# A change to a kernel

A Trainium2 kernel in Tile for eight cores. Each change is traced through the code before it is run; then its result is given, and at the end why.

## The inputs

From the reference program:

~~~python
D_MODEL = 1024
BATCH = 1
SEQ = 256
DEPTH = 1
EPS = 1e-5
NEG_INF = -1e30
A_HEADS = 8
A_HEAD_DIM = 64
A_WIDTH = A_HEADS * A_HEAD_DIM
A_PATTERNS = ((128, 1), (512, 4), (2048, 16))
A_QBLOCK = 64
B_HEADS = 8
B_NOPE = 64
B_ROPE = 32
B_V = 64
B_WIDTH = B_HEADS * B_V
Q_LORA = 256
KV_LORA = 128
ROPE_THETA = 10000.0
B_QBLOCK = 128
OFF_QA = 0
OFF_KA = OFF_QA + A_WIDTH
OFF_VA = OFF_KA + A_WIDTH
OFF_CQ = OFF_VA + A_WIDTH
OFF_CKV = OFF_CQ + Q_LORA
OFF_KR = OFF_CKV + KV_LORA
OFF_GA = OFF_KR + B_ROPE
OFF_GB = OFF_GA + D_MODEL
IN_COLS = OFF_GB + D_MODEL
N_EXPERTS = 32
TOP_K = 4
D_EXPERT = D_MODEL
SWIGLU_LIMIT = 7.0
SWIGLU_ALPHA = 1.702
MOE_BLOCK = 256
kernel_name = "hybrid_dilated_mla_moe_encoder"
_drawn_inputs = setup_float32
def setup_float32(seed: int = 0) -> dict:
    key = jax.random.key(0)
    ks = jax.random.split(key, 20)
    n = jax.random.normal
    f = jnp.float32
    return {
        "x": n(ks[0], (BATCH, SEQ, D_MODEL), f),
        "norm1_g": 1.0 + 0.02 * n(ks[1], (DEPTH, D_MODEL), f),
        "w_in": n(ks[2], (DEPTH, D_MODEL, IN_COLS), f) * D_MODEL ** -0.5,
        "q_a_norm_g": 1.0 + 0.02 * n(ks[3], (DEPTH, Q_LORA), f),
        "kv_a_norm_g": 1.0 + 0.02 * n(ks[4], (DEPTH, KV_LORA), f),
        "w_uq": n(ks[5], (DEPTH, Q_LORA, B_HEADS, B_NOPE + B_ROPE), f) * Q_LORA ** -0.5,
        "w_uk": n(ks[6], (DEPTH, KV_LORA, B_HEADS, B_NOPE), f) * KV_LORA ** -0.5,
        "w_uv": n(ks[7], (DEPTH, KV_LORA, B_HEADS, B_V), f) * KV_LORA ** -0.5,
        "w_a_out": n(ks[8], (DEPTH, A_WIDTH, D_MODEL), f) * A_WIDTH ** -0.5,
        "w_b_out": n(ks[9], (DEPTH, B_WIDTH, D_MODEL), f) * B_WIDTH ** -0.5,
        "w_o": n(ks[10], (DEPTH, D_MODEL, D_MODEL), f) * D_MODEL ** -0.5,
        "norm2_g": 1.0 + 0.02 * n(ks[11], (DEPTH, D_MODEL), f),
        "w_router": n(ks[12], (DEPTH, D_MODEL, N_EXPERTS), f) * D_MODEL ** -0.5,
        "b_router": 0.01 * n(ks[13], (DEPTH, N_EXPERTS), f),
        "w_gate_up": n(ks[14], (DEPTH, N_EXPERTS, D_MODEL, 2 * D_EXPERT), f) * D_MODEL ** -0.5,
        "b_gate_up": 0.02 * n(ks[15], (DEPTH, N_EXPERTS, 2 * D_EXPERT), f),
        "w_down": n(ks[16], (DEPTH, N_EXPERTS, D_EXPERT, D_MODEL), f) * D_EXPERT ** -0.5,
        "b_down": 0.02 * n(ks[17], (DEPTH, N_EXPERTS, D_MODEL), f),
        "final_g": 1.0 + 0.02 * n(ks[18], (D_MODEL,), f),
    }
def setup_float32(seed=0):
    import zlib
    import numpy as np
    out = dict(_drawn_inputs(seed))
    spreads = {}
    factors = {'q_a_norm_g': 8.0,
     'kv_a_norm_g': 5.21,
     'b_gate_up': 5.153,
     'b_down': 24.136,
     'final_g': 24.584,
     'norm2_g': 3.252,
     'b_router': 4.075}
    for name, (base, spread) in spreads.items():
        noise = np.random.default_rng([zlib.crc32(name.encode()), seed]).standard_normal(out[name].shape)
        drawn = base * np.exp(spread * noise) if base else spread * noise
        out[name] = __import__('jax').numpy.asarray(drawn.astype(out[name].dtype))
    for name, factor in factors.items():
        out[name] = (out[name] * factor).astype(out[name].dtype)
    return out
def setup_inputs():
    return {k: jnp.asarray(v).astype(jnp.bfloat16) for k, v in setup_float32(0).items()}
~~~

## The kernel

This version passes the check below. Lines that stand in the diff are not repeated here, as marked.

~~~python
import numpy as np
import ml_dtypes
import concourse.bass as bass
from concourse import mybir
BF = mybir.dt.bfloat16
F32 = mybir.dt.float32
ALU = mybir.AluOpType
ACTF = mybir.ActivationFunctionType
AX = mybir.AxisListType
G = [list(range(8))]
EPS = 1e-5
CAP = 64
NA = 12
NB = 6
OFF_CQ, OFF_GA, OFF_GB = 1536, 1952, 2976
S8 = ("core_a", "core_b", "hbm")
def input_shard_spec():
    return {
        "w_uq": (None, None, S8, None),
        "w_uk": (None, None, S8, None),
        "w_uv": (None, None, S8, None),
        "w_a_out": (None, None, S8),
        "w_b_out": (None, None, S8),
        "w_o": (None, None, S8),
        "w_router": (None, S8, None),
        "w_gate_up": (None, S8, None, None),
        "b_gate_up": (None, S8, None),
        "w_down": (None, S8, None, None),
        "b_down": (None, S8, None),
    }
# ... lines 31 to 48 stand in the diff
        bias = np.where(cnt > 0, -8.0 * slope * d, -8e30)
        bias = bias.reshape(2, 128, 256).transpose(1, 0, 2).reshape(128, 512)
# ... lines 51 to 57 stand in the diff
    return (
        cb.astype(ml_dtypes.bfloat16),
        np.stack(core).astype(ml_dtypes.bfloat16),
        pair.astype(np.float32),
        cs.astype(np.float32),
    )
def kernel(tc, ins, outs):
    nc = tc.nc
    out = outs[0]
    cb_np, core_np, pair_np, cs_np = _consts()
    cb_d = nc.inline_tensor(cb_np, name="cb_const")
    core_d = nc.inline_tensor(core_np, name="core_const")
    pair_d = nc.inline_tensor(pair_np, name="pair_const")
    cs_d = nc.inline_tensor(cs_np, name="cs_const")
    pid = nc.sync.partition_id()
    from contextlib import ExitStack
# ... lines 74 to 81 stand in the diff
            return psum.tile(shape, dt, name=name, tag="ps")
        x = ins["x"][0]
        w_in = ins["w_in"][0]
# ... lines 85 to 149 stand in the diff
            wt = wp.tile([128, 8, 512], BF, name="wt", tag="wt")
            if kind == "d":
                src = ins["w_down"][0, e, :, idx * 512:(idx + 1) * 512]
            else:
                off = (0 if kind == "g" else 1024) + idx * 512
                src = ins["w_gate_up"][0, e, :, off:off + 512]
            d = nc.sync.dma_start(out=wt[:], in_=src.rearrange("(k p) f -> p k f", p=128))
            if len(prev) >= 2:
                tc.add_manual_dep(d.ins, prev[-2].ins.name, mybir.DependencyInfo(mybir.DependencyClass.Sync, mybir.DependencyReason.DATA), reason="stream depth")
            prev.append(d)
            chunks[(e, kind, idx)] = wt
# ... lines 161 to 181 stand in the diff
            for k in range(8):
# ... lines 183 to 286 stand in the diff
            nc.vector.reciprocal(l[:], l[:])
            for t in range(2):
                nc.vector.tensor_scalar(p[:, t, :], p[:, t, :], l[:, t:t + 1], None, ALU.mult)
            pp = ps([128, 2, 256], F32, name="pp")
            for t in range(2):
                for j in range(2):
                    nc.tensor.transpose(pp[:, j, t * 128:(t + 1) * 128], p[:, t, j * 128:(j + 1) * 128], identf[:])
            pT = front.tile([128, 2, 256], F32, name=f"pT{which}", tag="pT")
            nc.scalar.copy(pT[:], pp[:])
            for j in range(2):
                nc.tensor.matmul(po[which * 64:which * 64 + 64, :], vab[:, which, j, :], pT[:, j, :], start=(j == 0), stop=(j == 1))
        sa = ps([128, 2, 256], name="sa")
        for t in range(2):
            nc.tensor.matmul(sa[:, t, :], qka[:, 0, t * 128:(t + 1) * 128], qka[:, 1, :], start=True, stop=False)
            nc.tensor.matmul(sa[:, t, :], ident, abias[:, t, :], start=False, stop=True)
        attend(0, sa, 0.125)
        sb = ps([128, 2, 256], name="sb")
        for t in range(2):
            nc.tensor.matmul(sb[:, t, :], qkb[0:96, 0, t * 128:(t + 1) * 128], qkb[0:96, 1, :], start=True, stop=True)
        attend(1, sb, 96.0 ** -0.5)
        osb = front.tile([128, 2, 256], BF, name="osb")
        split((osb[:, 0], osb[:, 1]), po[:])
        def gather(dst, src, pat, n=16):
            with tc.collective(replica_groups=G, shared_outs=[dst[:]], sems=1) as cc:
                (r,) = cc.sems
                inc = cc.remote_dma_broadcast_einops(dst[:], src[:], remote_sem=r, repeat=pat)
                cc.wait_inc(r, inc, acquire=[dst[:]])
        ev_o = front.tile([128, 8, 512], BF, name="ev_o")
        gather(ev_o, osb[:].rearrange("p v n -> p (v n)"), "R p f -> S p R f")
        pgt = ps([128, 2, 256], name="pgt")
        for j in range(2):
            proj(pgt[:, j, :], lambda k: wg[:, k, j, :])
        tg = front.tile([128, 2, 256], F32, name="tg")
        nc.vector.tensor_tensor(tg[:], pgt[:], R1b, ALU.mult)
        nc.scalar.activation(tg[:], tg[:], ACTF.Tanh, scale=0.5)
        py = [ps([128, 256], name=f"py{j}") for j in range(2)]
        for n in range(16):
            v, h = divmod(n, 8)
            for j in range(2):
                nc.tensor.matmul(py[j][:], wao[j * 64:j * 64 + 64, h, :], ev_o[j * 64:j * 64 + 64, h, v * 256:(v + 1) * 256], start=(n == 0), stop=(n == 15))
        mt = front.tile([128, 2, 256], F32, name="mt")
        for j in range(2):
            nc.vector.scalar_tensor_tensor(mt[:, j], tg[:, j], 1.0, py[j][:], ALU.add, ALU.mult)
        ms = front.tile([128, 256], F32, name="ms")
        nc.vector.tensor_tensor(ms[:], mt[:, 0, :], mt[:, 1, :], ALU.add)
        mrg = front.tile([128, 2, 256], BF, name="mrg")
        split((mrg[:, 0], mrg[:, 1]), ms[:])
        ev_m = front.tile([128, 8, 512], BF, name="ev_m", tag="t8")
        gather(ev_m, mrg[:].rearrange("p v n -> p (v n)"), "R p f -> S p R f")
        xcT = front.tile([128, 256], F32, name="xcT")
        pxt = ps([128, 256], BF, name="pxt")
        for t in range(2):
            nc.tensor.transpose(pxt[:, t * 128:(t + 1) * 128], xc[:, t, :], ident)
        nc.vector.tensor_copy(xcT[:], pxt[:])
        wrg = front.tile([128, 32], F32, name="wrg")
        nc.vector.tensor_scalar(wrg[:], wr[:], g2c[:], None, ALU.mult)
        px1 = ps([128, 256], name="px1")
        for n in range(16):
            v, k = divmod(n, 8)
            nc.tensor.matmul(px1[:], wo[:, k, :], ev_m[:, k, v * 256:(v + 1) * 256], start=(n == 0), stop=(n == 15))
        x1T = front.tile([128, 256], F32, name="x1T")
        nc.vector.scalar_tensor_tensor(x1T[:], px1[:], 0.5, xcT[:], ALU.mult, ALU.add)
        px2 = ps([128, 2, 128], name="px2")
        for t in range(2):
            nc.tensor.transpose(px2[:, t, :], x1T[:, t * 128:(t + 1) * 128], identf[:])
        pay = front.tile([128, 194], F32, name="pay")
        pf = pay[:, 128:194].rearrange("p (t l) -> p t l", t=2)
        for t in range(2):
            nc.scalar.activation(hT[:, 0, t, 0:128], px2[:, t, :], ACTF.Square, accum_out=pf[:, t, 32:33])
        nc.vector.tensor_copy(pay[:, 0:128].bitcast(BF), px2[:].rearrange("p t c -> p (t c)"))
        prt = ps([128, 2, 32], name="prt")
# ... lines 358 to 363 stand in the diff
        L = pool.tile([128, 2, 33], F32, name="L")
# ... lines 365 to 371 stand in the diff
        ex = pool.tile([128, 2, 32], F32, name="ex")
        sm = pool.tile([128, 2], F32, name="sm")
        for t in range(2):
            nc.vector.scalar_tensor_tensor(lg[:, t, :], L[:, t, 0:32], rs2[:, t:t + 1], brt[:], ALU.mult, ALU.add)
            nc.vector.max(top[:, t, :], lg[:, t, :])
        nc.vector.tensor_scalar(nv0[:].unsqueeze(2), top[:, :, 0:1], -1.0, None, ALU.mult)
        for t in range(2):
            nc.scalar.activation(ex[:, t, :], lg[:, t, :], ACTF.Exp, bias=nv0[:, t:t + 1])
            nc.vector.scalar_tensor_tensor(ex[:, t, :], lg[:, t, :], top[:, t, 3:4], ex[:, t, :], ALU.is_ge, ALU.mult, accum_out=sm[:, t:t + 1])
        nc.vector.reciprocal(sm[:], sm[:])
        exm = pool.tile([128, 2, 8, 4], F32, name="exm")
        ohb = onehot.unsqueeze(2).to_broadcast([128, 8, 4])
        for t in range(2):
            nc.vector.tensor_tensor(exm[:, t], ex[:, t, :].rearrange("p (r e) -> p r e", e=4), ohb, ALU.mult)
        el = pool.tile([128, 2, 4], F32, name="el")
        nc.vector.tensor_reduce(el[:], exm[:].rearrange("p t r e -> p t e r"), AX.X, ALU.add)
        mk = pool.tile([128, 2, 4], BF, name="mk")
        nc.vector.tensor_scalar(mk[:], el[:], 0.0, None, ALU.is_gt)
        gl = pool.tile([128, 2, 4], BF, name="gl")
        for t in range(2):
            nc.vector.tensor_scalar(gl[:, t, :], el[:, t, :], sm[:, t:t + 1], None, ALU.mult)
        pcs = ps([128, 2, 4], name="pcs")
        nc.tensor.matmul(pcs[:, 0, :], upper, mk[:, 0, :], start=True, stop=True)
        nc.tensor.matmul(pcs[:, 1, :], ones, mk[:, 0, :], start=True, stop=False)
        nc.tensor.matmul(pcs[:, 1, :], upper, mk[:, 1, :], start=False, stop=True)
        pos = pool.tile([128, 2, 4], F32, name="pos")
        nc.vector.tensor_tensor(pos[:], pcs[:], mk[:], ALU.mult)
        sel = pool.tile([128, 8, CAP], BF, name="sel")
        nc.vector.tensor_tensor(sel[:], iota1.unsqueeze(1).to_broadcast([128, 8, CAP]), pos[:].rearrange("p t e -> p (t e)").unsqueeze(2).to_broadcast([128, 8, CAP]), ALU.is_equal)
# ... lines 401 to 419 stand in the diff
        wpool2 = st.enter_context(tc.sbuf_pool(name="wts2", bufs=NB, reuse_waits="tile"))
        for i, o in enumerate(order[NA:]):
            stream(wpool2 if i < NB else wpool, *o)
        xg = late.tile([128, 8, 4 * CAP], BF, name="xg")
        for b in range(4):
            pg = ps([128, 2, 256], name="pg")
            for j in range(2):
# ... lines 427 to 437 stand in the diff
                pgu = ps([128, 2, 4, CAP], name="pgu")
                for j, kind in enumerate("gu"):
                    w = chunks[(e, kind, hf)]
                    for f in range(4):
                        for k in range(8):
                            nc.tensor.matmul(pgu[:, j, f, :], w[:, k, f * 128:(f + 1) * 128], xg[:, k, e * CAP:(e + 1) * CAP], start=(k == 0), stop=(k == 7))
                gu = work.tile([128, 2, 4, CAP], F32, name="gu")
                bb = bgu[:, e, :].rearrange("p (j h f) -> p j h f", j=2, h=2)[:, :, hf, :].unsqueeze(3).to_broadcast([128, 2, 4, CAP])
                nc.vector.tensor_tensor(gu[:], pgu[:], bb, ALU.add)
                th = work.tile([128, 4 * CAP], F32, name="th")
                gg = gu[:, 0].rearrange("p f s -> p (f s)")
                uu = gu[:, 1].rearrange("p f s -> p (f s)")
                nc.vector.tensor_scalar(gg, gg, 7.0, None, ALU.min)
                nc.scalar.activation(th[:], gg, ACTF.Tanh, scale=0.851)
# ... lines 452 to 481 stand in the diff
        pfs = ps([128, 1], name="pfs")
        nc.tensor.matmul(pfs[:], pair[:], fss[:], start=True, stop=True)
        frs = pool.tile([128, 1], F32, name="frs")
        nc.vector.tensor_scalar(frs[:], pfs[:], 1.0 / 1024, EPS, ALU.mult, ALU.add)
        nc.gpsimd.tensor_tensor(frs[:], frs[:], mhalf[:, 0:1], ALU.pow)
        fo = late.tile([128, 256], BF, name="fo")
# ... lines 488 to 495 stand in the diff
~~~

## The check

Each version is built for the chip and then run in the instruction-level simulator with its race detector on. The run must end, and the outputs must be finite and agree with the reference within bounds. A version can fail by a data race, a semaphore race, a deadlock, NaN or inf, wrong values, a read of memory that it has not written, or a refusal by the build. The simulator fills memory that was never written with NaN and refuses most reads of bytes that still belong to an earlier tile. Tile gives a tile its slot at its first write; tiles of one tag take their slots in the order in which the code first writes them, while other ready work may be reordered; a deadlock over slots is found when the kernel is built.

## Change 1, to the kernel above

~~~diff
--- before.py
+++ after.py
@@ -31,18 +31,15 @@
 def _consts():
     p = np.arange(128)
     i = np.arange(256)
-    ident = np.eye(128)
     upper = (p[:, None] <= p[None, :]).astype(np.float64)
     ones = np.ones((128, 128))
     iota1 = np.broadcast_to(np.arange(1, CAP + 1), (128, CAP))
     d = np.abs(i[:, None] - i[None, :])
     cnt = (d <= 64).astype(int) + (d % 4 == 0) + (d % 16 == 0)
     cmul = cnt.reshape(2, 128, 256).transpose(1, 0, 2).reshape(128, 512)
-    s0 = np.zeros((128, 64))
-    for k in range(128):
-        s0[k, k % 16] = 1
-        s0[k, 32 + 16 + k % 16] = 1
-    cb = np.concatenate([ident, upper, ones, iota1, cmul, s0], axis=1)
+    wide = np.zeros((128, 196))
+    wide[p, 67 + 4 * (p % 16)] = 1
+    cb = np.concatenate([upper, ones, iota1, wide, cmul], axis=1)
     core = []
     for c in range(8):
         slope = 2.0 ** (-(c + 1.0))
@@ -51,7 +48,7 @@
         oh = np.zeros((128, 8))
         oh[:, c] = 1
         core.append(np.concatenate([bias, oh], axis=1))
-    pair = (p[:, None] % 32 == p[None, :] % 32).astype(np.float64)
+    pair = (p[:, None] // 4 == p[None, :] // 4).astype(np.float64)
     inv = 10000.0 ** (-np.arange(0, 32, 2, dtype=np.float64) / 32)
     ang = inv[:, None] * i[None, :]
     cs = np.concatenate([np.tile(np.cos(ang), (2, 1)), np.tile(np.sin(ang), (2, 1))], axis=1)
@@ -74,8 +71,9 @@
     st = ExitStack()
     with st:
         pool = st.enter_context(tc.sbuf_pool(name="keep", bufs=1))
-        psum = st.enter_context(tc.psum_pool(name="ps", bufs=8))
         wpool = st.enter_context(tc.sbuf_pool(name="wts", bufs=NA))
+        pp_ = tc.psum_pool(name="ps", bufs=8)
+        psum = pp_.__enter__()
         fp = tc.sbuf_pool(name="front", bufs=1)
         front = fp.__enter__()
         def ps(shape, dt=F32, name="pst"):
@@ -85,65 +83,69 @@
         xs = front.tile([128, 2, 1024], BF, name="xs")
         for t in range(2):
             nc.sync.dma_start(out=xs[:, t, :], in_=x[t * 128:(t + 1) * 128, :])
-        g1 = front.tile([128, 8], BF, name="g1")
-        nc.scalar.dma_start(out=g1[:], in_=ins["norm1_g"][0].rearrange("(k p) -> p k", p=128), allow_slow_non_contiguous=True)
+        vr = front.tile([19, 128], BF, name="vr")
+        for o, n, v in ((0, 8, ins["norm1_g"][0]), (8, 8, ins["norm2_g"][0]), (16, 2, ins["q_a_norm_g"][0]), (18, 1, ins["kv_a_norm_g"][0])):
+            nc.scalar.dma_start(out=vr[o:o + n, :], in_=v.rearrange("(k p) -> k p", p=128))
+        identf = front.tile([128, 128], F32, name="identf")
+        nc.gpsimd.memset(identf[:], 1.0)
+        nc.gpsimd.affine_select(out=identf[:], in_=identf[:], compare_op=ALU.is_equal, fill=0.0, base=0, pattern=[[-1, 128]], channel_multiplier=1)
+        identt = pool.tile([128, 128], BF, name="identt")
+        nc.gpsimd.tensor_copy(identt[:], identf[:])
+        ident = identt[:]
+        onesf = front.tile([128, 128], F32, name="onesf")
+        nc.vector.memset(onesf[:], 1.0)
+        mhalf = pool.tile([128, 4], F32, name="mhalf")
+        nc.vector.memset(mhalf[:], -0.5)
+        wqk = front.tile([128, 8, 2, 96], BF, name="wqk")
+        for j in range(2):
+            nc.sync.dma_start(out=wqk[:, :, j, 0:64], in_=w_in[:, bass.ds(pid * 64 + 512 * j, 64)].rearrange("(k p) c -> p k c", p=128))
+        wl = front.tile([128, 8, 416], BF, name="wl")
+        nc.sync.dma_start(out=wl[:], in_=w_in[:, OFF_CQ:OFF_CQ + 416].rearrange("(k p) c -> p k c", p=128))
         cb = pool.tile([128, cb_np.shape[1]], BF, name="cb")
         nc.scalar.dma_start(out=cb[:], in_=cb_d[:, :])
-        ident = cb[:, 0:128]
-        upper = cb[:, 128:256]
-        ones = cb[:, 256:384]
-        iota1 = cb[:, 384:384 + CAP]
-        cmul = cb[:, 448:960].rearrange("p (t j) -> p t j", t=2)
-        s0 = cb[:, 960:992]
-        s1 = cb[:, 992:1024]
-        wl = front.tile([128, 8, 416], BF, name="wl")
-        nc.sync.dma_start(out=wl[:], in_=w_in[:, OFF_CQ:OFF_CQ + 416].rearrange("(k p) c -> p k c", p=128))
-        wqkv = front.tile([128, 8, 3, 64], BF, name="wqkv")
-        for j in range(3):
-            nc.sync.dma_start(out=wqkv[:, :, j, :], in_=w_in[:, bass.ds(pid * 64 + 512 * j, 64)].rearrange("(k p) c -> p k c", p=128))
-        core = pool.tile([128, 520], BF, name="core")
-        nc.sync.dma_start(out=core[:], in_=core_d[bass.ds(pid, 1), :, :].rearrange("o p c -> (o p) c"))
-        abias = core[:, 0:512].rearrange("p (t j) -> p t j", t=2)
-        onehot = core[:, 512:520]
+        upper = cb[:, 0:128]
+        ones = cb[:, 128:256]
+        iota1 = cb[:, 256:256 + CAP]
+        wide = cb[:, 320:516]
+        cmul = cb[:, 516:1028].rearrange("p (t j) -> p t j", t=2)
         csn = front.tile([128, 512], F32, name="csn")
         nc.scalar.dma_start(out=csn[64:96, :], in_=cs_d[:, :])
-        gq = front.tile([128, 2], BF, name="gq")
-        nc.scalar.dma_start(out=gq[:], in_=ins["q_a_norm_g"][0].rearrange("(k p) -> p k", p=128), allow_slow_non_contiguous=True)
-        gkv = front.tile([128, 1], BF, name="gkv")
-        nc.scalar.dma_start(out=gkv[:], in_=ins["kv_a_norm_g"][0].rearrange("(p o) -> p o", o=1))
         wuq = front.tile([128, 2, 96], BF, name="wuq")
         nc.scalar.dma_start(out=wuq[:], in_=ins["w_uq"][0].rearrange("(k p) h e -> p k (h e)", p=128))
         wuk = front.tile([128, 64], BF, name="wuk")
         nc.scalar.dma_start(out=wuk[:], in_=ins["w_uk"][0].rearrange("p h e -> p (h e)"))
         wuv = front.tile([128, 64], BF, name="wuv")
         nc.scalar.dma_start(out=wuv[:], in_=ins["w_uv"][0].rearrange("p h e -> p (h e)"))
+        core = pool.tile([128, 520], BF, name="core")
+        nc.sync.dma_start(out=core[:], in_=core_d[bass.ds(pid, 1), :, :].rearrange("o p c -> (o p) c"))
+        abias = core[:, 0:512].rearrange("p (t j) -> p t j", t=2)
+        onehot = core[:, 512:520]
+        wv = front.tile([128, 8, 64], BF, name="wv")
+        nc.sync.dma_start(out=wv[:], in_=w_in[:, bass.ds(pid * 64 + 1024, 64)].rearrange("(k p) c -> p k c", p=128))
         wg = front.tile([128, 8, 2, 128], BF, name="wg")
         for j, off in enumerate((OFF_GA, OFF_GB)):
             nc.sync.dma_start(out=wg[:, :, j, :], in_=w_in[:, bass.ds(pid * 128 + off, 128)].rearrange("(k p) c -> p k c", p=128))
         wao = front.tile([128, 8, 128], BF, name="wao")
         nc.sync.dma_start(out=wao[0:64], in_=ins["w_a_out"][0].rearrange("(h e) c -> e h c", e=64))
         nc.sync.dma_start(out=wao[64:128], in_=ins["w_b_out"][0].rearrange("(h e) c -> e h c", e=64))
+        xc = front.tile([128, 2, 128], BF, name="xc")
+        nc.sync.dma_start(out=xc[:], in_=x[:, bass.ds(pid * 128, 128)].rearrange("(t p) c -> p t c", p=128))
         wo = front.tile([128, 8, 128], BF, name="wo")
         nc.sync.dma_start(out=wo[:], in_=ins["w_o"][0].rearrange("(k p) c -> p k c", p=128))
-        xc = front.tile([128, 2, 128], BF, name="xc")
-        nc.sync.dma_start(out=xc[:], in_=x[:, bass.ds(pid * 128, 128)].rearrange("(t p) c -> p t c", p=128))
         wr = front.tile([128, 32], BF, name="wr")
-        nc.sync.dma_start(out=wr[:], in_=ins["w_router"][0])
+        nc.scalar.dma_start(out=wr[:], in_=ins["w_router"][0])
         g2c = front.tile([128, 1], BF, name="g2c")
         nc.sync.dma_start(out=g2c[:], in_=ins["norm2_g"][0, bass.ds(pid * 128, 128)].rearrange("(p o) -> p o", o=1))
-        g2 = pool.tile([128, 8], BF, name="g2")
-        nc.sync.dma_start(out=g2[:], in_=ins["norm2_g"][0].rearrange("(k p) -> p k", p=128), allow_slow_non_contiguous=True)
         brt = front.tile([128, 32], BF, name="brt")
-        nc.sync.dma_start(out=brt[:], in_=ins["b_router"][0:1, :].to_broadcast([128, 32]))
-        bgu = pool.tile([128, 4, 16], BF, name="bgu")
-        nc.sync.dma_start(out=bgu[:], in_=ins["b_gate_up"][0].rearrange("e (k p) -> p e k", p=128), allow_slow_non_contiguous=True)
+        nc.scalar.dma_start(out=brt[:], in_=ins["b_router"][0:1, :].to_broadcast([128, 32]))
+        bgr = front.tile([64, 128], BF, name="bgr")
+        nc.scalar.dma_start(out=bgr[:], in_=ins["b_gate_up"][0].rearrange("e (k p) -> (e k) p", p=128))
         bdn = pool.tile([4, 1024], BF, name="bdn")
-        nc.sync.dma_start(out=bdn[:], in_=ins["b_down"][0])
+        nc.scalar.dma_start(out=bdn[:], in_=ins["b_down"][0])
         pair = pool.tile([128, 128], F32, name="pair")
-        nc.sync.dma_start(out=pair[:], in_=pair_d[:, :])
+        nc.scalar.dma_start(out=pair[:], in_=pair_d[:, :])
         fgb = pool.tile([128, 256], BF, name="fgb")
-        for q in range(4):
-            nc.sync.dma_start(out=fgb[q * 32:(q + 1) * 32, :], in_=ins["final_g"][q * 256:(q + 1) * 256].unsqueeze(0).to_broadcast([32, 256]))
+        nc.scalar.dma_start(out=fgb[:].rearrange("(a q) c -> a q c", q=4), in_=ins["final_g"].rearrange("(q c) -> q c", q=4).unsqueeze(0).to_broadcast([32, 4, 256]))
         prev = []
         chunks = {}
         def stream(wp, e, kind, idx):
@@ -161,21 +163,18 @@
         order = [(e, k, i) for e in range(4) for (k, i) in (("g", 0), ("u", 0), ("g", 1), ("u", 1), ("d", 0), ("d", 1))]
         for o in order[:NA]:
             stream(wpool, *o)
-        mhalf = pool.tile([128, 2], F32, name="mhalf")
-        nc.vector.memset(mhalf[:], -0.5)
-        epst = pool.tile([128, 1], F32, name="epst")
-        nc.vector.memset(epst[:], EPS)
-        wsw = front.tile([128, 8, 32], BF, name="wsw")
-        nc.vector.tensor_scalar(wsw[:, :, 0:16], wl[:, :, 400:416], -1.0, None, ALU.mult)
-        nc.vector.tensor_copy(wsw[:, :, 16:32], wl[:, :, 384:400])
-        wuqs = front.tile([128, 2, 32], BF, name="wuqs")
-        nc.vector.tensor_scalar(wuqs[:, :, 0:16], wuq[:, :, 80:96], -1.0, None, ALU.mult)
-        nc.vector.tensor_copy(wuqs[:, :, 16:32], wuq[:, :, 64:80])
+        pvc = ps([128, 19], BF, name="pvc")
+        nc.tensor.transpose(pvc[:], vr[:], ident[0:19, 0:19])
+        vc = pool.tile([128, 19], F32, name="vc")
+        nc.vector.tensor_copy(vc[:], pvc[:])
+        g2 = vc[:, 8:16]
         ssq = front.tile([128, 2], F32, name="ssq")
         xj = front.tile([128, 2, 1024], BF, name="xj")
         hT32 = front.tile([128, 8, 256], F32, name="hT32", tag="t8")
         hT = front.tile([128, 2, 8, 256], BF, name="hT")
-        g1b = g1[:].unsqueeze(2).to_broadcast([128, 8, 128])
+        g1b = vc[:, 0:8].unsqueeze(2).to_broadcast([128, 8, 128])
+        for t in range(2):
+            nc.scalar.activation(xj[:, t, :], xs[:, t, :], ACTF.Square, accum_out=ssq[:, t:t + 1])
         for t in range(2):
             c = slice(t * 128, (t + 1) * 128)
             pt = ps([128, 8, 128], BF, name="pt")
@@ -183,104 +182,119 @@
                 nc.tensor.transpose(pt[:, k, :], xs[:, t, k * 128:(k + 1) * 128], ident)
             nc.vector.tensor_tensor(hT32[:, :, c], pt[:], g1b, ALU.mult)
             nc.scalar.copy(hT[:, 0, :, c], hT32[:, :, c])
-            nc.vector.tensor_tensor(hT[:, 1, :, c], hT32[:, :, c], hT[:, 0, :, c], ALU.subtract)
-        for t in range(2):
-            nc.scalar.activation(xj[:, t, :], xs[:, t, :], ACTF.Square, accum_out=ssq[:, t:t + 1])
+            eng = nc.gpsimd if t else nc.vector
+            eng.tensor_tensor(hT[:, 1, :, c], hT32[:, :, c], hT[:, 0, :, c], ALU.subtract)
+        e1 = front.tile([128, 2], F32, name="e1")
         rs1 = front.tile([128, 2], F32, name="rs1")
-        nc.vector.tensor_scalar(rs1[:], ssq[:], 1.0 / 1024, EPS, ALU.mult, ALU.add)
-        nc.gpsimd.tensor_tensor(rs1[:], rs1[:], mhalf[:], ALU.pow)
-        identf = front.tile([128, 128], F32, name="identf")
-        nc.gpsimd.tensor_copy(identf[:], ident)
-        onesf = front.tile([128, 128], F32, name="onesf")
-        nc.gpsimd.memset(onesf[:], 1.0)
+        nc.vector.tensor_scalar(e1[:], ssq[:], 1.0 / 1024, EPS, ALU.mult, ALU.add)
+        nc.gpsimd.tensor_tensor(rs1[:], e1[:], mhalf[:, 0:2], ALU.pow)
+        nc.vector.tensor_scalar(e1[:], e1[:], EPS, None, ALU.mult)
         diag = front.tile([128, 2, 128], F32, name="diag")
         for t in range(2):
             nc.vector.tensor_scalar(diag[:, t, :], identf[:], rs1[:, t:t + 1], None, ALU.mult)
-        def proj(dst, lhs, n=8):
+        for j in range(1):
+            nc.vector.tensor_copy(wqk[:, :, 0, 64:96], wl[:, :, 384:416])
+            nc.vector.tensor_scalar(wqk[:, :, 1, 64:80], wl[:, :, 400:416], -1.0, None, ALU.mult)
+            nc.vector.tensor_copy(wqk[:, :, 1, 80:96], wl[:, :, 384:400])
+        wuqs = front.tile([128, 2, 32], BF, name="wuqs")
+        nc.vector.tensor_scalar(wuqs[:, :, 0:16], wuq[:, :, 80:96], -1.0, None, ALU.mult)
+        nc.vector.tensor_copy(wuqs[:, :, 16:32], wuq[:, :, 64:80])
+        def proj(dst, lhs):
             for v in range(2):
-                for k in range(n):
-                    nc.tensor.matmul(dst, lhs(k), hT[:, v, k, :], start=(v == 0 and k == 0), stop=(v == 1 and k == n - 1))
+                for k in range(8):
+                    nc.tensor.matmul(dst, lhs(k), hT[:, v, k, :], start=(v == 0 and k == 0), stop=(v == 1 and k == 7))
         def split(dst, src):
             nc.scalar.copy(dst[0], src)
             nc.vector.tensor_tensor(dst[1], src, dst[0], ALU.subtract)
-        pcq = ps([128, 2, 256], name="pcq")
-        for m in range(2):
-            proj(pcq[:, m, :], lambda k: wl[:, k, m * 128:(m + 1) * 128])
-        pckv = ps([128, 256], name="pckv")
-        proj(pckv[:], lambda k: wl[:, k, 256:384])
+        plat = [ps([128, 256], name=f"plat{m}") for m in range(3)]
+        for m in range(3):
+            proj(plat[m][:], lambda k: wl[:, k, m * 128:(m + 1) * 128])
+        sq = front.tile([128, 3, 256], F32, name="sq")
+        cnh = [front.tile([128, 3, 256], BF, name=f"cnh{v}") for v in range(2)]
+        for m in range(3):
+            gv = vc[:, 16 + m:17 + m]
+            nc.scalar.activation(cnh[0][:, m, :], plat[m][:], ACTF.Copy, scale=gv)
+            nc.vector.scalar_tensor_tensor(cnh[1][:, m, :], plat[m][:], gv, cnh[0][:, m, :], ALU.mult, ALU.subtract)
+            nc.scalar.activation(sq[:, m, :], plat[m][:], ACTF.Square)
         pR = ps([128, 256], name="pR")
         nc.tensor.matmul(pR[:], onesf[:], diag[:].rearrange("p t j -> p (t j)"), start=True, stop=True)
         R1 = front.tile([128, 256], F32, name="R1")
         nc.scalar.copy(R1[:], pR[:])
         R1b = R1[:].unsqueeze(1).to_broadcast([128, 2, 256])
-        pqk = ps([128, 2, 256], name="pqk")
-        pqks = ps([128, 2, 256], name="pqks")
-        proj(pqk[64:96, 1, :], lambda k: wl[:, k, 384:416])
-        proj(pqks[64:96, 1, :], lambda k: wsw[:, k, :])
-        zc = front.tile([128, 3, 256], F32, name="zc")
-        nc.vector.tensor_tensor(zc[:, 0:2, :], pcq[:], R1b, ALU.mult)
-        nc.vector.tensor_tensor(zc[:, 2, :], pckv[:], R1[:], ALU.mult)
-        sq = front.tile([128, 3, 256], F32, name="sq", tag="sq")
-        nc.scalar.activation(sq[:], zc[:], ACTF.Square)
-        pss = ps([128, 2, 256], name="pss")
-        for m in range(2):
-            nc.tensor.matmul(pss[:, 0, :], onesf[:], sq[:, m, :], start=(m == 0), stop=(m == 1))
-        nc.tensor.matmul(pss[:, 1, :], onesf[:], sq[:, 2, :], start=True, stop=True)
-        lnr = front.tile([128, 2, 256], F32, name="lnr")
-        nc.scalar.activation(lnr[:, 0, :], pss[:, 0, :], ACTF.Ln, bias=epst[:], scale=1.0 / 256)
-        nc.scalar.activation(lnr[:, 1, :], pss[:, 1, :], ACTF.Ln, bias=epst[:], scale=1.0 / 128)
-        nc.scalar.activation(lnr[:], lnr[:], ACTF.Exp, scale=-0.5)
-        cn = front.tile([128, 3, 256], F32, name="cn", tag="sq")
-        for m in range(2):
-            nc.vector.scalar_tensor_tensor(cn[:, m, :], zc[:, m, :], gq[:, m:m + 1], lnr[:, 0, :], ALU.mult, ALU.mult)
-        nc.vector.scalar_tensor_tensor(cn[:, 2, :], zc[:, 2, :], gkv[:], lnr[:, 1, :], ALU.mult, ALU.mult)
-        cnh = [front.tile([128, 3, 256], BF, name=f"cnh{v}") for v in range(2)]
-        split((cnh[0][:], cnh[1][:]), cn[:])
-        pqka = ps([64, 2, 256], name="pqka")
+        cs1 = front.tile([128, 2, 256], F32, name="cs1")
+        csv = csn[64:96, :].rearrange("p (s n) -> p s n", s=2)
+        nc.gpsimd.tensor_tensor(cs1[64:96], csv, R1[64:96].unsqueeze(1).to_broadcast([32, 2, 256]), ALU.mult)
+        pa = [ps([96, 256], name=f"pa{j}") for j in range(2)]
         for j in range(2):
-            proj(pqka[:, j, :], lambda k: wqkv[:, k, j, :])
+            proj(pa[j][:], lambda k: wqk[:, k, j, :])
         qka = front.tile([64, 2, 256], F32, name="qka")
-        nc.vector.tensor_tensor(qka[:], pqka[:], R1[0:64].unsqueeze(1).to_broadcast([64, 2, 256]), ALU.mult)
-        pv = ps([128, 2, 2, 64], name="pv")
-        for t in range(2):
+        for j in range(2):
+            nc.vector.tensor_tensor(qka[:, j, :], pa[j][0:64], R1[0:64], ALU.mult)
+        qkb = front.tile([128, 2, 256], F32, name="qkb")
+        r1 = front.tile([128, 2, 256], F32, name="r1")
+        r2 = front.tile([128, 2, 256], F32, name="r2")
+        nc.vector.tensor_tensor(r1[64:96, 1], pa[0][64:96], cs1[64:96, 0], ALU.mult)
+        nc.vector.tensor_tensor(r2[64:96, 1], pa[1][64:96], cs1[64:96, 1], ALU.mult)
+        nc.gpsimd.tensor_tensor(qkb[64:96, 1], r1[64:96, 1], r2[64:96, 1], ALU.add)
+        pst = ps([128, 2, 2], name="pstat")
+        for t in range(2):
+            c = slice(t * 128, (t + 1) * 128)
+            for m in range(2):
+                nc.tensor.matmul(pst[:, 0, t:t + 1], sq[:, m, c], onesf[:, 0:1], start=(m == 0), stop=(m == 1))
+            nc.tensor.matmul(pst[:, 1, t:t + 1], sq[:, 2, c], onesf[:, 0:1], start=True, stop=True)
+        rsl = front.tile([128, 2, 2], F32, name="rsl")
+        nc.vector.scalar_tensor_tensor(rsl[:, 0, :], pst[:, 0, :], 1.0 / 256, e1[:], ALU.mult, ALU.add)
+        nc.vector.scalar_tensor_tensor(rsl[:, 1, :], pst[:, 1, :], 1.0 / 128, e1[:], ALU.mult, ALU.add)
+        nc.gpsimd.tensor_tensor(rsl[:].rearrange("p a t -> p (a t)"), rsl[:].rearrange("p a t -> p (a t)"), mhalf[:], ALU.pow)
+        diag2 = front.tile([128, 2, 128], F32, name="diag2")
+        for t in range(2):
+            nc.vector.tensor_scalar(diag2[:, t, :], identf[:], rsl[:, 1, t:t + 1], None, ALU.mult)
+        scq = front.tile([128, 2], F32, name="scq")
+        nc.vector.tensor_scalar(scq[:], rsl[:, 0, :], 96.0 ** -0.5, None, ALU.mult)
+        pqk = ps([128, 256], name="pqk")
+        for n in range(4):
+            v, k = divmod(n, 2)
+            nc.tensor.matmul(pqk[0:96, :], wuq[:, k, :], cnh[v][:, k, :], start=(n == 0), stop=(n == 3))
+        pqs = ps([128, 256], name="pqs")
+        for n in range(4):
+            v, k = divmod(n, 2)
+            nc.tensor.matmul(pqs[64:96, :], wuqs[:, k, :], cnh[v][:, k, :], start=(n == 0), stop=(n == 3))
+        pkn = ps([64, 256], name="pkn")
+        for v in range(2):
+            nc.tensor.matmul(pkn[:], wuk[:], cnh[v][:, 2, :], start=(v == 0), stop=(v == 1))
+        pR2 = ps([64, 256], name="pR2")
+        nc.tensor.matmul(pR2[:], onesf[:, 0:64], diag2[:].rearrange("p t j -> p (t j)"), start=True, stop=True)
+        R2 = front.tile([64, 256], F32, name="R2")
+        nc.scalar.copy(R2[:], pR2[:])
+        nc.scalar.copy(qkb[0:64, 0, :], pqk[0:64, :])
+        nc.vector.tensor_tensor(r1[64:96, 0], pqk[64:96], csv[:, 0], ALU.mult)
+        nc.vector.tensor_tensor(r2[64:96, 0], pqs[64:96], csv[:, 1], ALU.mult)
+        nc.gpsimd.tensor_tensor(qkb[64:96, 0], r1[64:96, 0], r2[64:96, 0], ALU.add)
+        nc.vector.tensor_tensor(qkb[0:64, 1, :], pkn[:], R2[:], ALU.mult)
+        vab = front.tile([128, 2, 2, 64], F32, name="vab")
+        pv = [ps([128, 2, 64], name=f"pv{w}") for w in range(2)]
+        for t in range(2):
+            c = slice(t * 128, (t + 1) * 128)
             for v in range(2):
                 for k in range(8):
-                    nc.tensor.matmul(pv[:, 0, t, :], hT[:, v, k, t * 128:(t + 1) * 128], wqkv[:, k, 2, :], start=(v == 0 and k == 0), stop=(v == 1 and k == 7))
-        for n in range(4):
-            v, k = divmod(n, 2)
-            nc.tensor.matmul(pqk[0:96, 0, :], wuq[:, k, :], cnh[v][:, k, :], start=(n == 0), stop=(n == 3))
-        for n in range(4):
-            v, k = divmod(n, 2)
-            nc.tensor.matmul(pqks[64:96, 0, :], wuqs[:, k, :], cnh[v][:, k, :], start=(n == 0), stop=(n == 3))
-        for v in range(2):
-            nc.tensor.matmul(pqk[0:64, 1, :], wuk[:], cnh[v][:, 2, :], start=(v == 0), stop=(v == 1))
-        for t in range(2):
+                    nc.tensor.matmul(pv[0][:, t, :], hT[:, v, k, c], wv[:, k, :], start=(v == 0 and k == 0), stop=(v == 1 and k == 7))
             for v in range(2):
-                nc.tensor.matmul(pv[:, 1, t, :], cnh[v][:, 2, t * 128:(t + 1) * 128], wuv[:], start=(v == 0), stop=(v == 1))
-        vab = front.tile([128, 2, 2, 64], F32, name="vab")
-        for t in range(2):
-            nc.vector.tensor_scalar(vab[:, 0, t, :], pv[:, 0, t, :], rs1[:, t:t + 1], None, ALU.mult)
-        nc.scalar.copy(vab[:, 1], pv[:, 1])
-        qkb = front.tile([128, 2, 256], F32, name="qkb")
-        nc.scalar.copy(qkb[0:64, :, :], pqk[0:64, :, :])
-        r1 = front.tile([128, 2, 256], F32, name="r1")
-        r2 = front.tile([128, 2, 256], F32, name="r2")
-        cs2 = front.tile([128, 2, 2, 256], F32, name="cs2", tag="xj")
-        nc.gpsimd.tensor_copy(cs2[64:96, :, 0, :], csn[64:96, :].rearrange("p (s n) -> p s n", s=2))
-        nc.vector.tensor_tensor(cs2[64:96, :, 1, :], csn[64:96, :].rearrange("p (s n) -> p s n", s=2), R1[64:96].unsqueeze(1).to_broadcast([32, 2, 256]), ALU.mult)
-        nc.vector.tensor_tensor(r1[64:96], pqk[64:96], cs2[64:96, 0], ALU.mult)
-        nc.vector.tensor_tensor(r2[64:96], pqks[64:96], cs2[64:96, 1], ALU.mult)
-        nc.vector.tensor_tensor(qkb[64:96], r1[64:96], r2[64:96], ALU.add)
+                nc.tensor.matmul(pv[1][:, t, :], cnh[v][:, 2, c], wuv[:], start=(v == 0), stop=(v == 1))
+            nc.scalar.mul(vab[:, 0, t, :], pv[0][:, t, :], rs1[:, t:t + 1])
+            nc.scalar.mul(vab[:, 1, t, :], pv[1][:, t, :], rsl[:, 1, t:t + 1])
         po = ps([128, 256], name="po")
         def attend(which, s, scale):
             nm = front.tile([128, 2], F32, name=f"nm{which}")
             nc.vector.tensor_reduce(nm[:], s[:], AX.X, ALU.max, negate=True)
-            nc.vector.tensor_scalar(nm[:], nm[:], scale, None, ALU.mult)
+            if which:
+                nc.vector.tensor_tensor(nm[:], nm[:], scq[:], ALU.mult)
+            else:
+                nc.vector.tensor_scalar(nm[:], nm[:], scale, None, ALU.mult)
             l = front.tile([128, 2], F32, name=f"l{which}")
             p = front.tile([128, 2, 256], F32, name=f"p{which}", tag="p")
             for t in range(2):
                 if which:
-                    nc.scalar.activation(p[:, t, :], s[:, t, :], ACTF.Exp, bias=nm[:, t:t + 1], scale=scale, accum_out=l[:, t:t + 1])
+                    nc.scalar.activation(p[:, t, :], s[:, t, :], ACTF.Exp, bias=nm[:, t:t + 1], scale=scq[:, t:t + 1], accum_out=l[:, t:t + 1])
                 else:
                     nc.scalar.activation(p[:, t, :], s[:, t, :], ACTF.Exp, bias=nm[:, t:t + 1], scale=scale)
                     nc.vector.scalar_tensor_tensor(p[:, t, :], p[:, t, :], 1.0, cmul[:, t, :], ALU.mult, ALU.mult, accum_out=l[:, t:t + 1])
@@ -358,6 +372,10 @@
         for t in range(2):
             nc.tensor.matmul(prt[:, t, :], x1T[:, t * 128:(t + 1) * 128], wrg[:], start=True, stop=True)
         nc.vector.tensor_copy(pf[:, :, 0:32], prt[:])
+        pbg = ps([128, 64], BF, name="pbg")
+        nc.tensor.transpose(pbg[:], bgr[:], ident[0:64, 0:64])
+        bgu = pool.tile([128, 4, 16], F32, name="bgu")
+        nc.scalar.copy(bgu[:].rearrange("p e k -> p (e k)"), pbg[:])
         ev_x = pool.tile([128, 8, 194], F32, name="ev_x")
         gather(ev_x, pay, "R p f -> S p R f")
         xv = ev_x[:, :, 0:128].bitcast(BF)
@@ -365,7 +383,7 @@
         nc.vector.tensor_reduce(L[:].rearrange("p t l -> p (t l)"), ev_x[:, :, 128:194].rearrange("p r l -> p l r"), AX.X, ALU.add)
         rs2 = pool.tile([128, 2], F32, name="rs2")
         nc.vector.tensor_scalar(rs2[:].unsqueeze(2), L[:, :, 32:33], 1.0 / 1024, EPS, ALU.mult, ALU.add)
-        nc.gpsimd.tensor_tensor(rs2[:], rs2[:], mhalf[:], ALU.pow)
+        nc.gpsimd.tensor_tensor(rs2[:], rs2[:], mhalf[:, 0:2], ALU.pow)
         lg = pool.tile([128, 2, 32], F32, name="lg")
         top = pool.tile([128, 2, 8], F32, name="top")
         nv0 = pool.tile([128, 2], F32, name="nv0")
@@ -401,19 +419,8 @@
         selr = pool.tile([128, 2, 4 * CAP], BF, name="selr")
         for t in range(2):
             nc.vector.tensor_scalar(selr[:, t, :], sel[:, t * 4:(t + 1) * 4, :].rearrange("p e s -> p (e s)"), rs2[:, t:t + 1], None, ALU.mult)
-        selg = pool.tile([128, 8, CAP], BF, name="selg")
-        nc.gpsimd.tensor_tensor(selg[:], sel[:], gl[:].rearrange("p t e -> p (t e)").unsqueeze(2).to_broadcast([128, 8, CAP]), ALU.mult)
-        sgT = pool.tile([128, 2, 256], BF, name="sgT")
-        pst = ps([128, 2, 256], BF, name="pst2")
-        for pr in range(2):
-            for t in range(2):
-                nc.tensor.transpose(pst[:, pr, t * 128:(t + 1) * 128], selg[:, t * 4 + pr * 2:t * 4 + pr * 2 + 2, :].rearrange("p e s -> p (e s)"), ident)
-        nc.scalar.copy(sgT[:], pst[:])
-        pgT = ps([4, 256], BF, name="pgT")
-        for t in range(2):
-            nc.tensor.transpose(pgT[:, t * 128:(t + 1) * 128], gl[:, t, :], ident)
-        gT = pool.tile([4, 256], BF, name="gT")
-        nc.scalar.copy(gT[:], pgT[:])
+        selg = pool.tile([128, 8, 2, CAP], BF, name="selg")
+        nc.gpsimd.tensor_tensor(selg[:], sel[:].unsqueeze(2).to_broadcast([128, 8, 2, CAP]), gl[:].rearrange("p t e -> p (t e)").unsqueeze(2).unsqueeze(3).to_broadcast([128, 8, 2, CAP]), ALU.mult)
         fp.__exit__(None, None, None)
         late = st.enter_context(tc.sbuf_pool(name="late", bufs=1, reuse_waits="tile"))
         work = st.enter_context(tc.sbuf_pool(name="work", bufs=2, reuse_waits="tile"))
@@ -427,11 +434,40 @@
                 r = b * 2 + j
                 for t in range(2):
                     nc.tensor.matmul(pg[:, j, :], xv[:, r, t * 128:(t + 1) * 128], selr[:, t, :], start=(t == 0), stop=(t == 1))
-            nc.vector.tensor_tensor(xg[:, b * 2:b * 2 + 2, :], pg[:], g2[:, b * 2:b * 2 + 2].unsqueeze(2).to_broadcast([128, 2, 256]), ALU.mult)
+            if b % 2 == 0:
+                nc.vector.tensor_tensor(xg[:, b * 2:b * 2 + 2, :], pg[:], g2[:, b * 2:b * 2 + 2].unsqueeze(2).to_broadcast([128, 2, 256]), ALU.mult)
+            else:
+                for j in range(2):
+                    nc.scalar.mul(xg[:, b * 2 + j, :], pg[:, j, :], g2[:, b * 2 + j:b * 2 + j + 1])
+        pp_.__exit__(None, None, None)
+        acc_ = st.enter_context(tc.psum_pool(name="acc", bufs=1, reuse_waits="tile"))
+        psum = st.enter_context(tc.psum_pool(name="ps2", bufs=4, reuse_waits="tile"))
+        acc = [[acc_.tile([128, 2, 256], F32, name=f"acc{g}{t}") for t in range(2)] for g in range(2)]
         yin = late.tile([128, 2, 8, 128], BF, name="yin")
         for t in range(2):
             nc.gpsimd.tensor_tensor(yin[:, t], xv[:, :, t * 128:(t + 1) * 128], onehot.unsqueeze(2).to_broadcast([128, 8, 128]), ALU.mult)
-        ys = [late.tile([128, 1024], BF, name=f"ys{pr}") for pr in range(2)]
+        sgT = late.tile([128, 4, 256], BF, name="sgT")
+        gT = late.tile([4, 256], BF, name="gT")
+        def prep():
+            for pr in range(2):
+                pst = ps([128, 2, 256], BF, name="pst2")
+                for j in range(2):
+                    for t in range(2):
+                        nc.tensor.transpose(pst[:, j, t * 128:(t + 1) * 128], selg[:, t * 4 + pr * 2 + j].rearrange("p d s -> p (d s)"), ident)
+                nc.scalar.copy(sgT[:, pr * 2:pr * 2 + 2, :], pst[:])
+            pgT = ps([4, 256], BF, name="pgT")
+            for t in range(2):
+                nc.tensor.transpose(pgT[:, t * 128:(t + 1) * 128], gl[:, t, :], ident)
+            nc.scalar.copy(gT[:], pgT[:])
+            for t in range(2):
+                for h in range(2):
+                    for g in range(2):
+                        q = h * 2 + g
+                        c = slice(q * 256, (q + 1) * 256)
+                        nc.tensor.matmul(acc[g][t][:, h, :], ident, yin[:, t].rearrange("p r c -> p (r c)")[:, c], start=True, stop=False)
+                        nc.tensor.matmul(acc[g][t][:, h, :], gT[:, t * 128:(t + 1) * 128], bdn[:, c], start=False, stop=False)
+        part = [late.tile([128, 2, 2, 256], BF, name=f"part{h}") for h in range(2)]
+        rcv = [late.tile([128, 2, 2, 256], BF, name=f"rcv{h}") for h in range(2)]
         for e in range(4):
             act = work.tile([128, 8, CAP], BF, name="act")
             for hf in range(2):
@@ -452,30 +488,36 @@
                 nc.vector.tensor_scalar(uu, uu, 7.0, -7.0, ALU.min, ALU.max)
                 nc.vector.scalar_tensor_tensor(gg, th[:], 1.0, gg, ALU.add, ALU.mult)
                 nc.vector.scalar_tensor_tensor(act[:, hf * 4:(hf + 1) * 4, :].rearrange("p f s -> p (f s)"), uu, 1.0, gg, ALU.add, ALU.mult)
-            lo = (e % 2) * 64
+            if e == 0:
+                prep()
             for h in range(2):
                 w = chunks[(e, "d", h)]
-                pd = ps([128, 512], name="pd")
+                pd = ps([128, 256], name="pd")
                 for k in range(8):
-                    nc.tensor.matmul(pd[lo:lo + 64, :], act[:, k, :], w[:, k, :], start=(k == 0), stop=(k == 7))
-                nc.scalar.mul(ys[e // 2][lo:lo + 64, h * 512:(h + 1) * 512], pd[lo:lo + 64, :], 0.5)
-        part = late.tile([128, 2, 1024], BF, name="part")
+                    for g in range(2):
+                        nc.tensor.matmul(pd[g * 64:g * 64 + 64, :], act[:, k, :], w[:, k, g * 256:(g + 1) * 256], start=(k == 0), stop=(k == 7))
+                ys = work.tile([128, 256], BF, name="ys")
+                nc.scalar.mul(ys[:], pd[:], 0.5)
+                for t in range(2):
+                    for g in range(2):
+                        r = slice(g * 64, g * 64 + 64)
+                        nc.tensor.matmul(acc[g][t][:, h, :], sgT[r, e, t * 128:(t + 1) * 128], ys[r, :], start=False, stop=(e == 3))
+                if e == 3:
+                    for t in range(2):
+                        nc.vector.tensor_copy(part[h][:, t, 0, :], acc[0][t][:, h, :])
+                        nc.scalar.copy(part[h][:, t, 1, :], acc[1][t][:, h, :])
+                    with tc.collective(replica_groups=G, shared_outs=[rcv[h][:]], sems=1) as cc:
+                        (r,) = cc.sems
+                        inc = cc.remote_dma_broadcast_einops(rcv[h][:].rearrange("p t g c -> p t (g c)"), part[h][:].rearrange("p t g c -> p t (g c)"), remote_sem=r, rearrange="R (S p) t c -> S (R p) t c")
+                        cc.wait_inc(r, inc, acquire=[rcv[h][:]])
+        pf2 = ps([128, 256], name="pf2")
+        n = 0
         for h in range(2):
-            for t in range(2):
-                pc = ps([128, 512], name="pc")
-                nc.tensor.matmul(pc[:], gT[:, t * 128:(t + 1) * 128], bdn[:, h * 512:(h + 1) * 512], start=True, stop=False)
-                for pr in range(2):
-                    nc.tensor.matmul(pc[:], sgT[:, pr, t * 128:(t + 1) * 128], ys[pr][:, h * 512:(h + 1) * 512], start=False, stop=(pr == 1))
-                nc.vector.tensor_tensor(part[:, t, h * 512:(h + 1) * 512], pc[:], yin[:, t].rearrange("p r c -> p (r c)")[:, h * 512:(h + 1) * 512], ALU.add)
-        rcv = late.tile([128, 2, 1024], BF, name="rcv")
-        with tc.collective(replica_groups=G, shared_outs=[rcv[:]], sems=1) as cc:
-            (r,) = cc.sems
-            inc = cc.remote_dma_broadcast_einops(rcv[:], part[:], remote_sem=r, rearrange="R (S p) t c -> S (R p) t c")
-            cc.wait_inc(r, inc, acquire=[rcv[:]])
-        pf2 = ps([128, 256], name="pf2")
-        for q in range(4):
-            for t, s in enumerate((s0, s1)):
-                nc.tensor.matmul(pf2[q * 32:(q + 1) * 32, :], s, rcv[:, t, q * 256:(q + 1) * 256], start=(t == 0), stop=(t == 1))
+            for g in range(2):
+                for t in range(2):
+                    off = 67 - t * 64 - (h * 2 + g)
+                    nc.tensor.matmul(pf2[:], wide[:, off:off + 128], rcv[h][:, t, g, :], start=(n == 0), stop=(n == 7))
+                    n += 1
         fss = pool.tile([128, 1], F32, name="fss")
         fj = late.tile([128, 256], F32, name="fj")
         nc.scalar.activation(fj[:], pf2[:], ACTF.Square, accum_out=fss[:])
@@ -488,8 +530,7 @@
         nc.vector.scalar_tensor_tensor(fo[:], pf2[:], frs[:], fgb[:], ALU.mult, ALU.mult)
         ev_f = late.tile([128, 8, 256], BF, name="ev_f")
         gather(ev_f, fo, "R p f -> S p R f")
-        ov = out[0].rearrange("(t r p) (q c) -> q t p r c", t=2, r=8, q=4)
-        for q in range(4):
-            for t in range(2):
-                eng = nc.sync if (q + t) % 2 else nc.scalar
-                eng.dma_start(out=ov[q, t], in_=ev_f[q * 32 + t * 16:q * 32 + t * 16 + 16, :, :])
+        ov = out[0].flatten().rearrange("(t r m c) -> t m r c", t=2, r=8, m=64)
+        for t in range(2):
+            eng = nc.scalar if t else nc.sync
+            eng.dma_start(out=ov[t], in_=ev_f[t * 64:(t + 1) * 64, :, :])
~~~

### Trace

1. The hunks in order.
- Constants: `ident` and `s0` leave `cb`; a `wide` table of 196 columns enters; `pair` groups `p // 4`.
- Pools: `psum` becomes `pp_`, entered by hand.
- Loads: `vr`, `wqk`, `wv`, `bgr` and `fgb` are new or reshaped, and queues move.
- `vc` comes from a transpose of `vr`; part of `hT` moves to GpSimd; `e1` is added.
- Latents stay unnormalised, with statistics in `pst`, `rsl`, `scq`, `R2`.
- `attend` takes `scq`.
- `bgu` comes from a transpose.
- `selg` gains a doubled dimension; the `sgT`/`gT` building moves.
- `xg` evacuation is split over two engines.
- Four `acc` banks plus `ps2` with 4 slots replace the old pool; `prep()` is added, and each expert accumulates into `acc`.
- The return exchange is split by `h`; the `pf2` sum and output store are re-indexed.

2. `cb` widths: upper 0:128, ones 128:256, iota1 256:320, wide 320:516, cmul 516:1028. The concatenation gives 128+128+64+196+512 = 1028, so every slice matches.

3. Does `vc` hold what its readers expect? `vr` rows 0–7 are norm1, 8–15 norm2, 16–17 q, 18 kv: 19 rows, all loaded. The transpose gives `pvc` [128, 19] in bf16. The PSUM page says such a transpose writes pairs of 2-byte slots, so the odd count zeroes the half-word after element 18. Nothing reads that half-word. `vc[:, 8:16]` is norm2 and `16 + m` the latent gains, so the names agree.

4. Is `identf` ready before use? `memset` and `affine_select` write it, and `identt` copies it, all through tracked tiles on GpSimd. `mhalf` has 4 columns; its users take `0:2` or all four, the latter for a `rsl` of 2×2. Shapes agree.

5. Is the deferred norm algebra right? With z unnormalised, the wanted factor is rs1·(rs1²·mean z² + EPS)^-½, which equals (mean z² + EPS/rs1²)^-½. `e1` first holds 1/rs1² and is then multiplied by EPS, so `rsl` is that factor. The multiplication comes after the `pow` that reads `e1`. Queries get it through `scq`, keys through `R2`, values through `scale=rsl[:, 1, t:t+1]`. The rotary key takes `cs1`, which holds `csv` times `R1`. `sq` uses `plat` without the gain. The values survive.

6. Operand legality here: GpSimd touches `hT32`, `hT`, `csv`, `R1`, `r1`, `r2`, `qkb`, all SBUF. VectorE instructions reading `pa`, `plat`, `pqk`, `pkn` have one PSUM input each. `csn` is written only on 64:96 and read only there. No illegal operand is seen.

7. `fgb`: the destination is `fgb[:].rearrange("(a q) c -> a q c", q=4)`. Dim 0 steps 4 partitions and dim 1 steps one. The DMA page warns that a non-leading dim stepping whole partitions mis-addresses on trn2. Would the simulated DMA show it? The printed lines do not say whether the pattern is merged back to one partition dim; flat, it is 128 rows in order. By the flat reading, partition 4a+q gets quarter q, as `fo` wants. The doubt stays open.

8. PSUM pools: `ps` closes over `psum`, which is rebound after `pp_.__exit__`. Four `acc` tiles of [128, 2, 256] F32 take 2 KiB each, so one bank each; with `ps2` of 4 that makes 8. Space fits. Slots of `ps2` go to short-lived tiles: `pgu`, `pst2`, `pgT`, `pd`, `pf2`, `pfs`. No tile of that tag is held across a cycle in the lines shown.

9. `pd` groups: inside `k`, `g` alternates between `pd[0:64]` and `pd[64:128]`, so two groups are open at once in one bank. The first covers quadrants 0 and 1, the second quadrants 2 and 3. The first-matmul clear covers the bank on written quadrants only, so g=1's start leaves g=0's bits alone. Independent.

10. `acc` groups: do two groups share a bank and the same quadrants? `prep()` issues, for t=0:
- h=0, g=0: `acc[0][0][:, 0, :]` with `ident`, `start=True, stop=False`; then `gT`/`bdn`, `start=False`.
- h=0, g=1: the same in `acc[1][0]`.
- h=1, g=0: `acc[0][0][:, 1, :]` with `start=True`, then the bias.
- h=1, g=1 likewise.

Bank `acc[0][0]` therefore gets a start on columns 0–255, then a second start on columns 256–511, all 128 partitions each. The first group is still open: its `stop=True` comes only at `e == 3`.

11. What does the second start do? The Trainium skill's PSUM page says it clears the written-bits of the whole 2 KiB bank over the written quadrants, not the data. After h=1's start, columns 0–255 hold yin + bias with bits clear; columns 256–511 become set. The bias for h=1 adds properly.

12. First trip after that, e=0, h=0: `nc.tensor.matmul(acc[g][t][:, h, :], sgT[r, e, ...], ys[r, :], start=False, stop=(e == 3))`. The bits of columns 0–255 are clear, so this overwrites and sets them. The yin and `bdn` terms there are gone. At e=0, h=1 the bits are set, so it adds. Middle trip e=2, h=0 adds onto expert 0 and 1 only. Last trip e=3, h=0: `part[0]` is copied out holding the four experts' sum without residual or down bias. All four banks behave alike.

13. Could reordering save it? Whichever half's start comes later in a bank clears the other half. With both starts in `prep()` ahead of expert 0's scatter, one half always loses. Swapping t or g moves nothing, since those choose other banks.

14. Size of the loss: `c = slice(q * 256, ...)`, `q = h * 2 + g`, so h=0 is columns 0–511. The residual of cores 0–3 and a `b_down` scaled by 24.136, weighted by the gates, vanish from half the output row. The final norm's sum in `fss` is off too, which also rescales the other half. The values stay finite.

15. Remaining places: `off = 67 - t*64 - q` runs from 0 to 67, and `off + 128` is at most 195. Row p goes to partition t·64 + 4·(p mod 16) + q, matching `pair` and the `ov` index m. `sgT` rows 64:128 duplicate the slots through the doubled `selg`, and `ys` rows match. Vector and scalar copies of `acc[0]` and `acc[1]` sit in different banks. `rcv[0]` and `rcv[1]` are separate tiles with separate semaphores.

16. Weighing: the cleared bits in `acc` act on every schedule and raise no error, so the run should end with finite numbers far from the reference. The `fgb` pattern is a lesser possibility that could show as unwritten bytes. The forecast is wrong values, from the second `start=True` in each `acc` bank.

Verdict before the run: it gives wrong values (chance of passing: 4 in 100).

### Result

The version read memory that it had not written, or went out of bounds.

~~~text
concourse.bass_interp.WorkerFailure: Worker process crashed during simulation: 1 (exit code 1), 2 (exit code 1), 3 (exit code 1), 4 (exit code 1), 5 (exit code 1), 6 (exit code 1), 7 (exit code 1), 8 (exit code 1)
Worker 1 raised ValueError: fgb_166: access pattern [[1024, 32], [1, 1024]] at element offset 0, with 2-byte elements, spans bytes [0, 2048) of each partition, counted from the tensor's first byte there, but the tensor's bytes there are [0, 512). On trn2 a run past the end does not wrap into the next partition: it lands on whatever is allocated after the tensor in the same one. Keep the access inside the tensor, or allocate one tensor that covers the whole range
(The other workers' errors are in this exception's `raised`, and on stderr.)
~~~

## Trying a fix

Step 7 names the fault: `(a q) c -> a q c` on `fgb` merged into [[1024, 32], [1, 1024]], 2048 bytes against the tile's 512. Each four-row block needs its own DMA. Steps 10 to 12 hold too: each `acc` bank may start only once, so that line is mended as well.

~~~diff
--- before.py
+++ after.py
@@ -146,5 +146,6 @@
         nc.scalar.dma_start(out=pair[:], in_=pair_d[:, :])
         fgb = pool.tile([128, 256], BF, name="fgb")
-        nc.scalar.dma_start(out=fgb[:].rearrange("(a q) c -> a q c", q=4), in_=ins["final_g"].rearrange("(q c) -> q c", q=4).unsqueeze(0).to_broadcast([32, 4, 256]))
+        for a in range(32):
+            nc.scalar.dma_start(out=fgb[a * 4:(a + 1) * 4, :], in_=ins["final_g"].rearrange("(q c) -> q c", q=4))
         prev = []
         chunks = {}
@@ -465,5 +466,5 @@
                         q = h * 2 + g
                         c = slice(q * 256, (q + 1) * 256)
-                        nc.tensor.matmul(acc[g][t][:, h, :], ident, yin[:, t].rearrange("p r c -> p (r c)")[:, c], start=True, stop=False)
+                        nc.tensor.matmul(acc[g][t][:, h, :], ident, yin[:, t].rearrange("p r c -> p (r c)")[:, c], start=(h == 0), stop=False)
                         nc.tensor.matmul(acc[g][t][:, h, :], gT[:, t * 128:(t + 1) * 128], bdn[:, c], start=False, stop=False)
         part = [late.tile([128, 2, 2, 256], BF, name=f"part{h}") for h in range(2)]
~~~

Each `fgb` DMA now covers four whole partitions of 512 bytes, and 32 of them fill all 128 rows with quarter p % 4. The `h == 1` matmuls find their bits cleared by the `h == 0` start and overwrite, so both halves keep residual and bias. This rests on TensorE taking the `h == 0` start first in each bank. A further fault in the return exchange or final norm could still show. A pass is more likely than not. Chance of passing: 66 in 100.

The patched version stopped with an error in the simulator.

~~~text
concourse.bass_interp.WorkerFailure: Worker process crashed during simulation: 1 (exit code 1), 2 (exit code 1), 3 (exit code 1), 4 (exit code 1), 5 (exit code 1), 6 (exit code 1), 7 (exit code 1), 8 (exit code 1)
Worker 1 raised RuntimeError: I-1583: start=False matmul into acc00_762 outside an open accumulation group in that PSUM bank (none started, already stopped, or the data belongs to another group): missing start=True?
(The other workers' errors are in this exception's `raised`, and on stderr.)
~~~

### A second try, on top of the first

The `fgb` fault is gone, and the first try's `acc` line fell short. The new message says that `I-1583`, a `start=False` matmul into `acc00_762`, meets no open group that owns its place. It is likely the last expert's `h == 1` matmul into `acc[0][0]`: the `h == 0` matmul before it in that bank had `stop=True`, and the message lists a group already stopped. Two starts clear each other's bits. The repair must open each bank with one matmul over both halves. It should also close both together, since a stop at `h == 0` precedes the last `h == 1` matmul. The down bias can open and the residual, on all 128 rows, can close, with both exchanges after it.

~~~diff
--- before.py
+++ after.py
@@ -462,10 +462,6 @@
             nc.scalar.copy(gT[:], pgT[:])
             for t in range(2):
-                for h in range(2):
-                    for g in range(2):
-                        q = h * 2 + g
-                        c = slice(q * 256, (q + 1) * 256)
-                        nc.tensor.matmul(acc[g][t][:, h, :], ident, yin[:, t].rearrange("p r c -> p (r c)")[:, c], start=(h == 0), stop=False)
-                        nc.tensor.matmul(acc[g][t][:, h, :], gT[:, t * 128:(t + 1) * 128], bdn[:, c], start=False, stop=False)
+                for g in range(2):
+                    nc.tensor.matmul(acc[g][t][:], gT[:, t * 128:(t + 1) * 128], bdn[:].rearrange("p (h g c) -> p h g c", h=2, g=2)[:, :, g, :], start=True, stop=False)
         part = [late.tile([128, 2, 2, 256], BF, name=f"part{h}") for h in range(2)]
         rcv = [late.tile([128, 2, 2, 256], BF, name=f"rcv{h}") for h in range(2)]
@@ -503,13 +499,16 @@
                     for g in range(2):
                         r = slice(g * 64, g * 64 + 64)
-                        nc.tensor.matmul(acc[g][t][:, h, :], sgT[r, e, t * 128:(t + 1) * 128], ys[r, :], start=False, stop=(e == 3))
-                if e == 3:
-                    for t in range(2):
-                        nc.vector.tensor_copy(part[h][:, t, 0, :], acc[0][t][:, h, :])
-                        nc.scalar.copy(part[h][:, t, 1, :], acc[1][t][:, h, :])
-                    with tc.collective(replica_groups=G, shared_outs=[rcv[h][:]], sems=1) as cc:
-                        (r,) = cc.sems
-                        inc = cc.remote_dma_broadcast_einops(rcv[h][:].rearrange("p t g c -> p t (g c)"), part[h][:].rearrange("p t g c -> p t (g c)"), remote_sem=r, rearrange="R (S p) t c -> S (R p) t c")
-                        cc.wait_inc(r, inc, acquire=[rcv[h][:]])
+                        nc.tensor.matmul(acc[g][t][:, h, :], sgT[r, e, t * 128:(t + 1) * 128], ys[r, :], start=False, stop=False)
+        for t in range(2):
+            for g in range(2):
+                nc.tensor.matmul(acc[g][t][:], ident, yin[:, t].rearrange("p r c -> p (r c)").rearrange("p (h g c) -> p h g c", h=2, g=2)[:, :, g, :], start=False, stop=True)
+        for h in range(2):
+            for t in range(2):
+                nc.vector.tensor_copy(part[h][:, t, 0, :], acc[0][t][:, h, :])
+                nc.scalar.copy(part[h][:, t, 1, :], acc[1][t][:, h, :])
+            with tc.collective(replica_groups=G, shared_outs=[rcv[h][:]], sems=1) as cc:
+                (r,) = cc.sems
+                inc = cc.remote_dma_broadcast_einops(rcv[h][:].rearrange("p t g c -> p t (g c)"), part[h][:].rearrange("p t g c -> p t (g c)"), remote_sem=r, rearrange="R (S p) t c -> S (R p) t c")
+                cc.wait_inc(r, inc, acquire=[rcv[h][:]])
         pf2 = ps([128, 256], name="pf2")
         n = 0
~~~

One start over 512 columns sets every bit of a bank, the expert matmuls add inside that group, and one stop over the same columns ends it before any copy. The sums keep bias, residual and four experts. New risks are the stepped three-dimensional moving operand, which no printed matmul uses, and matmuls on half of the group's columns. A later fault in the exchange or the norm may also remain hidden. A pass is likely. Chance of passing: 74 in 100.

The patched version passed the check.

The run confirms that the `fgb` load and the `acc` groups now pass; the patched version was not run on a chip. The patch cures both faults. It gives up the early exchange: both halves are now sent after the last expert. Moving the residual to a closing matmul was not tested alone. The first try's "needs its own DMA" is too strong: a [4, 256] load spread by a matmul would also serve. The second try's "must open each bank with one matmul over both halves" is too strong as well: closing each half's group after every expert and adding the sums in SBUF would also avoid two open halves in a bank.

## Why change 1 failed

The rule for `fgb` is the one in the Trainium skill's DMA page: the DGE takes the partition from dim 0 alone, and later steps stay inside that partition's row. On trn2 the page reports that such a pattern builds, runs and puts data in unrelated SBUF bytes. Before the change `fgb[q * 32:(q + 1) * 32, :]` was loaded in four DMAs, a plain partition range each.

The second fault has two rules. On a chip, by the skill's PSUM page, the change's second `start=True` in a bank clears the first half's written-bits, and the next matmul there overwrites the residual and bias. The simulator also refuses a `start=False` matmul, issued as this kernel issues its `acc` matmuls, outside an open group. The first try's message names `acc00_762` but no columns; the likely place is the last expert's `h == 1` matmul, after the `h == 0` matmul's `stop=True` in the same bank. The page allows the first try's form, one start per bank, on a chip if the starting matmul is issued first. Before the change each `pc` bank had one group, opened over all its 512 columns.

The trace in hindsight. Step 7 went wrong. It cited the warning that fits the load, then left open whether the pattern "is merged back to one partition dim" and assumed that a flat reading was possible. The page denies that reading, and 4 × 256 elements of two bytes do not fit a 512-byte row. Step 16 then ranked it as lesser, although this load comes before any use of `acc`, so the verdict named wrong values where the run refused an access. Its claim that the cleared bits "raise no error" holds for a chip by the PSUM page; the simulator checks accumulation groups, and no run showed what it does with the two starts. Step 4 is wrong on a small point: `frs` takes `mhalf[:, 0:1]`, a third form beside the two it lists, and that shape fits too.

Steps 10 to 13 hold by the PSUM page: the later `start=True` in each `acc` bank clears the earlier half's bits. No run reached those two starts, since the load stopped the first run and the first try had already altered them. Its run shows that dropping the second start is not enough for the simulator; the patched version opens and closes each bank over both halves and passes.

Step 9's `pd` groups lie in different quadrants and stand in the passing version.

To carry over. In an SBUF-side DMA pattern, only the first dim may step partitions: check the steps as well as the counts of all later dims, and see that their span stays inside the tile's bytes per partition. When two halves of a PSUM bank accumulate over the same trips in the same quadrants, a second start there clears the first half's bits. On a chip it is enough that only the first matmul issued there starts; one opening matmul that covers both halves also passed in this simulator.
